# A change to a kernel

A Trainium2 kernel in Tile. Each change is traced through the code before it is run; then its result is given, and at the end why.

## The inputs

From the reference program:

~~~python
D_MODEL = 1024
BATCH = 1
SEQ = 512
DEPTH = 1
MEM_LEN = 256
HEAD_DIM = 64
CHUNK = 128
A_GROUPS = 4
A_WIDTH = D_MODEL // 2
A_GROUP_W = A_WIDTH // A_GROUPS
SWA_HEADS = 4
SWA_KV_HEADS = 2
SWA_WIDTH = SWA_HEADS * HEAD_DIM
SWA_KV_WIDTH = SWA_KV_HEADS * HEAD_DIM
WINDOW = 128
MEM_HEADS = 4
MEM_WIDTH = MEM_HEADS * HEAD_DIM
MIX_WIDTH = A_WIDTH + SWA_WIDTH + MEM_WIDTH
IN_WIDTH = 2 * A_WIDTH + SWA_WIDTH + 2 * SWA_KV_WIDTH + MEM_WIDTH + MIX_WIDTH
N_BUCKETS = 32
MAX_DISTANCE = 128
EPS = 1e-6
NEG = -1e30
CHUNK_2 = 64
Q_BLOCK = 128
N_HEADS = 16
N_KV_HEADS = 4
ROPE_DIM = HEAD_DIM // 4
ROPE_THETA = 500000.0
IDX_HEADS = 8
IDX_DIM = 64
TOPK_MAX = 256
SSD_D_INNER = 2 * D_MODEL
SSD_HEAD_DIM = 64
SSD_HEADS = SSD_D_INNER // SSD_HEAD_DIM
SSD_GROUPS = 4
SSD_STATE = 128
SSD_CONV = 4
SSD_XBC = SSD_D_INNER + 2 * SSD_GROUPS * SSD_STATE
N_EXPERT_GROUPS = 4
EXPERTS_PER_GROUP = 8
EXPERT_TOPK = 2
EXPERT_HIDDEN = 256
Q_W = N_HEADS * HEAD_DIM
IN_PROJ_W = sum(SPLITS)
def setup_inputs(seed=0):
    out = dict(first_inputs(seed))
    for name, value in second_inputs(seed + 1).items():
        if name != "x":
            out[name + "_2"] = value
    return out
def setup_inputs(seed=0):
    import zlib
    import numpy as np
    out = dict(_drawn_inputs(seed))
    spreads = {}
    factors = {'mem_norm_g': 4.134,
     'v_norm_b': 4.674,
     'attn_sinks': 4.891,
     'attn_norm_2': 2.69,
     'q_norm_2': 8.0,
     'k_norm_2': 7.108,
     'idx_k_norm_2': 5.445,
     'conv_b_2': 2.752,
     'ssd_norm_2': 3.827,
     'ffn_norm_2': 2.819,
     'b_route_group_2': 4.547,
     'b_route_expert_2': 5.974,
     'd_skip_2': 2.997}
    for name, (base, spread) in spreads.items():
        noise = np.random.default_rng([zlib.crc32(name.encode()), seed]).standard_normal(out[name].shape)
        drawn = base * np.exp(spread * noise) if base else spread * noise
        out[name] = __import__('jax').numpy.asarray(drawn.astype(out[name].dtype))
    for name, factor in factors.items():
        out[name] = (out[name] * factor).astype(out[name].dtype)
    return out
~~~

## The kernel

This version passes the check below. Parts that the changes do not touch are left out, as marked.

~~~python
from contextlib import ExitStack
from itertools import chain
import numpy as np
import concourse.bass as bass
import concourse.tile as tile
from concourse import mybir
from concourse._compat import with_exitstack
F32 = mybir.dt.float32
F32R = mybir.dt.float32r
BF16 = mybir.dt.bfloat16
I32 = mybir.dt.int32
U32 = mybir.dt.uint32
# ... lines 13 to 16 left out
P = 128
T = 512
NT = 4
# ... lines 20 to 22 left out
def run(gen):
    for _ in gen:
        pass
# ... lines 26 to 34 left out
class Ker:
# ... lines 36 to 46 left out
    def banks(self, mm, aux, acc=1):
# ... lines 48 to 51 left out
        self.ps = self.pss.enter_context(self.tc.tile_pool(name=self.nm("ps"), bufs=2, space=PSUM, reuse_waits="tile"))
    def nm(self, s):
        self.n += 1
        return f"{s}_{self.n}"
    def tb(self, dt=F32):
        t = self.big.tile([P, 1024], dt, tag="tb", name=self.nm("tb"), bufs=self.ntb)
# ... lines 58 to 79 left out
    def pmm(self):
        t = self.ps.tile([P, 512], F32, tag="mm", name=self.nm("pmm"), bufs=self.nb[0])
        return t
    def paux(self):
        self.na4 += 1
        if self.aux4 and self.na4 % 4 == 0:
            return self.pacc()
        return self.ps.tile([P, 512], F32, tag="aux", name=self.nm("paux"), bufs=self.nb[1])
    def pacc(self):
        t = self.ps.tile([P, 512], F32, tag="acc", name=self.nm("pacc"), bufs=self.nb[2])
# ... lines 90 to 99 left out
        on = self.const.tile([P, 2], BF16, name="on16")
# ... lines 101 to 111 left out
        self.ident = self.cst[:, 0:128]
# ... lines 113 to 115 left out
        self.iota1 = self.cst[:, 385:449]
# ... lines 117 to 122 left out
    def rows(self, name, pool, eng=None):
        src = self.a[name]
# ... lines 125 to 131 left out
    def rv(self, name):
        o, n, first = RV[name]
        return (self.rvt1 if first else self.rvt)[:, o:o + n]
    def wsplit(self, raw, pool_lo=False, dve_hi=False, wp=None, later=None):
        nc = self.nc
        wp, nw, tag = wp or (self.wp, self.nw, "")
        hi = wp.tile([P, 1024], F32R, tag="whi" + tag, name=self.nm("whi"), bufs=nw)
        nc.vector.tensor_copy(hi, raw) if dve_hi else nc.scalar.copy(hi, raw)
        lo = wp.tile([P, 1024], F32R, tag="wlo" + tag, name=self.nm("wlo"), bufs=nw)
# ... lines 141 to 146 left out
    def wload(self, key):
        raw = self.tb()
        src = self.a[key[0]]
# ... lines 150 to 171 left out
    def gemm_t(self, units, xh, xl, kts, done, cols=2, n=T):
# ... lines 173 to 176 left out
        for u, ks in zip(units, kts):
            hi, lo = self.wget(*u)
            w = 1024 // len(ks)
            for i, k in enumerate(ks):
                first, last = m == 0, m == nk - 1
# ... lines 182 to 191 left out
    def gemm_t2(self, us, xh, xl, dones):
        nc = self.nc
        ps = [[self.pmm(), self.pmm()] for _ in us]
        for j in range(2):
            ws = [self.wget(*u[j]) for u in us]
# ... lines 197 to 209 left out
    def gemm_th(self, us, xh, xl, done):
        nc = self.nc
        ps = [[self.pmm(), self.pmm()] for _ in us]
        ws = [[self.wget(*x, hold=True) for x in u] for u in us]
# ... lines 214 to 230 left out
    def gemm_rh(self, us, xh, xl, dones):
        nc = self.nc
        ps = [[self.pmm(), self.pmm()] for _ in us]
        ws = [[self.wget(*u[j], hold=True) for u in us] for j in range(2)]
# ... lines 235 to 251 left out
    def gemm_r2(self, us, xh, xl, dones, before=None):
        nc = self.nc
        ps = [[self.pmm(), self.pmm()] for _ in us]
        for j in range(2):
            ws = [self.wget(*u[j]) for u in us]
# ... lines 257 to 271 left out
    def gemm_r(self, units, xh, xl, done, nt=NT):
# ... lines 273 to 292 left out
        return self.tc.manual_schedule(engines=e | {nc.gpsimd.engine} if pool else e) if self.man else ExitStack()
    def split(self, src, g=None, hi=None, lo=None):
# ... lines 295 to 305 left out
    def rms_col(self, ssq, nt, n, eps=EPS, t0=0):
        nc = self.nc
        pc = self.paux()
# ... lines 309 to 325 left out
    def acc_sq(self, acc, src, first, eng=None):
# ... lines 327 to 391 left out
    def rel_bias(self):
# ... lines 393 to 397 left out
        oh = self.t2()[:nb, :384]
# ... lines 399 to 408 left out
        src = bass.AP(tensor=scr.tensor, offset=scr.offset + 127, ap=[[4 * 384 - 1, P], [384, 4], [1, 256]])
# ... lines 410 to 442 left out
    def block1(self):
# ... lines 444 to 468 left out
            def f(pr):
                for t in range(NT):
                    nc.scalar.activation(av[t][:, g * 256:(g + 1) * 256], pr[t], AF.Copy, scale=rcs[0][:, t:t + 1])
# ... lines 472 to 516 left out
            def f(ps):
                qs = [self.t2() for _ in range(2)]
                for q, p in zip(qs, ps):
                    nc.vector.tensor_tensor(q, p, rb, op=ALU.mult)
                for q in qs:
                    for j in range(2):
                        out.append(self.q_stack(q[j * 64:j * 64 + 64], j))
# ... lines 524 to 547 left out
        nc.gpsimd.tensor_tensor(g4(wtri), g4(wsp), self.tri.unsqueeze(1).to_broadcast([P, 4, P]), op=ALU.mult)
# ... lines 549 to 557 left out
        def logits(u):
# ... lines 559 to 564 left out
            for i in range(2):
# ... lines 566 to 575 left out
                hs = slice(2 * i, 2 * i + 2)
# ... lines 577 to 585 left out
            nm = self.sm([P, 4], "anm")
            nc.vector.tensor_scalar(nm, mx, -1.0, None, op0=ALU.mult)
            st[u] = [L3, wk, mx, nm]
        def expo(u):
            L3, wk, mx, nm = st[u]
# ... lines 591 to 593 left out
            if u[0] == 0:
                es = self.sm([P, 4], "aes")
# ... lines 596 to 642 left out
            def f(ps):
                us = [self.t2() for _ in range(2)]
                for u, p in zip(us, ps):
                    nc.vector.tensor_tensor(u, p, rb, op=ALU.mult)
                ss = []
                for c in range(2):
                    gi = 2 * g + c
                    pm = self.paux()
                    for t in range(NT):
                        nc.tensor.matmul(pm[:, t * P:(t + 1) * P], vc[t][:, gi * P:(gi + 1) * P],
                                         wtri[:, gi * P:(gi + 1) * P], start=True, stop=True)
                    s = self.t2()
                    nc.vector.tensor_tensor(g4(s), g4(pm), bsp[:, gi:gi + 1].to_broadcast([P, 4, P]), op=ALU.add)
                    ss.append(s)
                self.gelu2(us)
                for u, s in zip(us, ss):
                    nc.vector.scalar_tensor_tensor(s, s, 0.5, u, op0=ALU.mult, op1=ALU.mult)
                    ya.append(s)
# ... lines 661 to 663 left out
            def f(ps):
                zs = self.silu_from(ps, rbh)
                for c, z in enumerate(zs):
                    k = 2 * g + c
                    y = ya[k] if k < 4 else (ob if k < 6 else oc)[:, (k % 2) * 512:(k % 2 + 1) * 512]
                    nc.gpsimd.tensor_tensor(z, z, y, op=ALU.mult)
                for z in zs:
                    h, l = self.split(z)
                    yh.append(h)
                    yl.append(l)
            return f
        z = [self.gemm_t(u1(7 + g), hh, hl, KK, z_done(g)) for g in range(4)]
        units = [(0, n) for n in range(NT)] + [(1, n) for n in range(NT)]
# ... lines 677 to 684 left out
        for k in range(8):
            if k % 2 == 0:
                xt = self.tL() if k < 6 else self.t4()
# ... lines 688 to 693 left out
            def f(ps, ts=slice(0, T)):
                for c in range(2):
                    k = 2 * g + c
                    nc.vector.tensor_copy(os_[k][:, ts], ps[c][:, ts])
                    if g == 3 and ts.start == 0:
                        osq.append(self.t2())
                    self.acc_sq(osq[max(k - 5, 0)][:, ts], ps[c][:, ts], k in (0, 6, 7))
# ... lines 701 to 705 left out
        for h, _ in enumerate(self.gemm_th([uo(2), uo(3)], yh, yl, lambda g, p, ts: o_done(2 + g)(p, ts))):
# ... lines 707 to 748 left out
    def block2(self, hh, hl, ssq):
# ... lines 750 to 759 left out
            def f(pr):
                for t in range(NT):
                    nc.scalar.activation(dst(t), pr[t], AF.Copy, scale=r["c"][:, t:t + 1])
# ... lines 763 to 780 left out
            def f(ps):
                t_ = self.t2()
                nc.vector.tensor_tensor(t_, ps[0], rbh, op=ALU.mult)
                nc.scalar.activation(t_, t_, AF.Tanh)
                nc.scalar.dma_start(self.gd[i], t_)
# ... lines 786 to 967 left out
        units = [(kv, c, b) for kv in range(4) for c in range(2) for b in range(NT)]
        pr = prep_all()
# ... lines 970 to 979 left out
    def ssd_prep(self):
        nc, tc = self.nc, self.tc
        dtr = self.misc[:, :, 72:104]
        big = lambda n: self.c2.tile([P, NT, 32], F32, name=n)
# ... lines 984 to 1005 left out
        nw = 24 * 5
# ... lines 1007 to 1020 left out
        pr = self.paux()
# ... lines 1022 to 1056 left out
            def f(ps):
                if i == 0:
                    d["xs"], d["y"] = self.t8(), self.t8()
                self.conv_silu(ps, (4 * g + 2 * i, 4 * g + 2 * i + 1), (d["xs"][:, 2 * i], d["xs"][:, 2 * i + 1]), rb)
                for j in (2 * i, 2 * i + 1):
                    nc.scalar.activation(d["y"][:, j], d["xs"][:, j], AF.Copy, scale=self.pv("d_skip", 4 * g + j))
# ... lines 1063 to 1065 left out
            def f(ps):
                self.silu_from(ps, rbh, d["z"][2 * i:2 * i + 2])
# ... lines 1068 to 1073 left out
    def ssd_chain(self, g, need):
# ... lines 1075 to 1077 left out
        hs = slice(8 * g, 8 * g + 8)
# ... lines 1079 to 1082 left out
        def s0(c):
# ... lines 1084 to 1096 left out
            pc = self.paux()
# ... lines 1098 to 1104 left out
            if c < NT - 1:
                bt = s["bt"] = self.ms([P, P], "bt")
                nc.scalar.copy(bt, pc[:, P:2 * P])
                xe = s["xe"] = self.t2()
# ... lines 1109 to 1120 left out
        def s2(c):
# ... lines 1122 to 1124 left out
            py = self.pacc()
# ... lines 1126 to 1156 left out
        pr = self.bcast_rows(r, NT)
# ... lines 1158 to 1170 left out
            def f(ps):
                for i in range(2):
                    m = self.mB[2 * c + i]
                    if g == 0:
                        nc.scalar.copy(m, ps[i])
                    else:
                        nc.vector.tensor_tensor(m, ps[i], m, op=ALU.add)
                if then:
                    then(c)
# ... lines 1180 to 1208 left out
            def f(ps):
                for t_, p in zip(ma[2 * g:2 * g + 2], ps):
                    nc.vector.scalar_tensor_tensor(t_, t_, 1.0, p, op0=ALU.add, op1=ALU.mult)
# ... lines 1212 to 1222 left out
        for _ in range(4):
# ... lines 1224 to 1239 left out
    def block2c(self, mh, ml):
        nc, a, pool = self.nc, self.a, self.p4
        wr = pool.tile([P, 8, 36], F32, name="wr")
        nc.scalar.dma_start(wr, a["wroute"])
        grow = self.rows("ffn_row", pool)
        for k in range(8):
            nc.gpsimd.tensor_scalar(wr[:, k], wr[:, k], self.pv("ffn_g", k), None, op0=ALU.mult)
        self.hth = [self.tb(F32R) for _ in range(4)]
        self.htl = [self.tb(F32R) for _ in range(4)]
        self.ssq3 = [pool.tile([P, T], F32, name="ssq3")]
# ... lines 1250 to 1255 left out
        def done(g, ps, ts=slice(0, T)):
# ... lines 1257 to 1266 left out
        def logits(g, t0, n, ks=None):
            for k in ks or (2 * g, 2 * g + 1):
                for t in range(t0, t0 + n):
                    nc.tensor.matmul(pl[:, t * 36:(t + 1) * 36], xs[k][:, t * P:(t + 1) * P], wr[:, k],
                                     start=(k == 0 and t == 0), stop=(k == 7), skip_group_check=True)
        def rows(g, t0, n):
            for k in (2 * g, 2 * g + 1):
# ... lines 1274 to 1276 left out
                nc.scalar.copy(self.acc[:, t0:t0 + n, ks], v(pt))
                hf = self.t2()[:, :n * P]
                nc.vector.tensor_tensor(v(hf), v(pt), grow[:, ks].unsqueeze(1).to_broadcast([P, n, P]), op=ALU.mult)
                c = k % 2 * 512 + t0 * P
                c = slice(c, c + n * P)
                nc.scalar.copy(self.hth[k // 2][:, c], hf)
# ... lines 1283 to 1285 left out
        run(self.gemm_t2([uo(0), uo(1)], mh, ml, [lambda ps: done(0, ps), lambda ps: done(1, ps)]))
# ... lines 1287 to 1295 left out
                rows(2, ts.start // P, 2)
        last = []
        self.route_start()
        gt = self.gemm_th([uo(2), uo(3)], mh, ml, half)
        next(gt)
# ... lines 1301 to 1306 stand in the diff
        ts = slice(256, 512)
        pc = self.rms_sum(self.ssq3[:1], 2, False)
        with self.norm1(True):
            done(3, last, ts)
            hf = self.hf()
            v = lambda x: x.rearrange("p (t d) -> p t d", t=2)
            pts, hs, cs = {}, {}, {}
            for k in (6, 7):
                pts[k] = self.tpose([xs[k][:, t * P:(t + 1) * P] for t in (2, 3)])[:, :256]
                hs[k] = hf[:, k % 2 * 256:k % 2 * 256 + 256]
                cs[k] = slice(k % 2 * 512 + 256, k % 2 * 512 + 512)
                nc.vector.tensor_tensor(v(hs[k]), v(pts[k]), grow[:, k * P:(k + 1) * P].unsqueeze(1).to_broadcast([P, 2, P]),
# ... lines 1319 to 1321 left out
            self.rms_sum(self.ssq3[1:], 2, True, pc)
            logits(3, 2, 2, (7,))
            r = self.route(1, pc)
            next(r)
            for k in (6, 7):
                nc.scalar.copy(self.hth[3][:, cs[k]], hs[k])
                nc.gpsimd.tensor_tensor(self.htl[3][:, cs[k]], hs[k], self.hth[3][:, cs[k]], op=ALU.subtract)
            for k in (6, 7):
                nc.scalar.copy(self.acc[:, 2:4, k * P:(k + 1) * P], v(pts[k]))
            run(r)
            self.route_end()
    def route_start(self):
        pool = self.pa
        tl = lambda n, w, dt=F32: pool.tile([P, NT, w], dt, name=n)
        kp = lambda n, w: self.pa.tile([P, NT, w], F32, name=n)
        self.r = dict(lg=kp("lg", 36), gm=kp("gm", 1), v8=kp("v8", 8), ei=kp("ei", 2), oh=[kp("oh0", 32), kp("oh1", 32)],
                      eq=tl("eq", 4), gi=tl("gi", 1), em=tl("em", 32), i8=tl("i8", 8, U32), mb=tl("mb", 32, BF16),
                      mx=pool.tile([P, 2], F32, name="mx"))
    def rms_sum(self, ssq, t0, last=True, pc=None):
        first = pc is None
        if first:
            pc = self.paux()
        for i, s in enumerate(ssq):
            for t in range(2):
                self.nc.tensor.matmul(pc[:, t:t + 1], s[:, (t0 + t) * P:(t0 + t + 1) * P], self.ones[:, 0:1],
                                      start=(first and i == 0 and t == 0), stop=(last and i == len(ssq) - 1), skip_group_check=True)
        return pc
    def hf(self):
        return self.p4.tile([P, T], F32, tag="hf", name=self.nm("hf"), bufs=1)
    def route(self, h, pc):
# ... lines 1352 to 1354 left out
        lg, gm, v8, ei, eq, gi, em, i8, mb = (self.r[n][:, ts] for n in ("lg", "gm", "v8", "ei", "eq", "gi", "em", "i8", "mb"))
        oh = [o[:, ts] for o in self.r["oh"]]
        c = self.sm([P, 4], "rc")
        nc.vector.tensor_scalar(c[:, :2], pc[:, :2], 1.0 / 1024, EPS, op0=ALU.mult, op1=ALU.add)
# ... lines 1359 to 1366 left out
        nc.vector.tensor_tensor(eq, gl, gm.to_broadcast([P, 2, 4]), op=ALU.is_equal)
        nc.vector.scalar_tensor_tensor(eq, eq, -64.0, iota[:, 0:4].unsqueeze(1).to_broadcast([P, 2, 4]), op0=ALU.mult, op1=ALU.add)
        nc.vector.tensor_reduce(gi, eq, axis=AX.X, op=ALU.min)
        nc.vector.tensor_tensor(eq, eq, gi.to_broadcast([P, 2, 4]), op=ALU.not_equal)
# ... lines 1371 to 1380 left out
        nc.vector.tensor_tensor(mb, oh[0], oh[1], op=ALU.add)
# ... lines 1382 to 1391 left out
        nc.vector.tensor_tensor(self.posm[:, ts], pp[:, :64].rearrange("p (t e) -> p t e", t=2), mb, op=ALU.mult)
        nc.vector.tensor_reduce(self.r["mx"][:, h:h + 1], pp[:, 64:96], axis=AX.X, op=ALU.max)
        r8 = rc[:, :2].unsqueeze(2).to_broadcast([P, 2, 8])
        for i in (4, 5):
            w6 = self.wc[:, ts].rearrange("p t j (b e) -> p t j b e", e=6)[:, :, :, :, i]
            nc.gpsimd.tensor_copy(w6[:, :, 0], r8)
            nc.gpsimd.tensor_tensor(w6[:, :, 1], r8, w6[:, :, 0], op=ALU.subtract)
    def route_end(self):
# ... lines 1400 to 1403 left out
        pt = self.paux()
        for t in range(NT):
            nc.tensor.transpose(pt[:32, t * P:(t + 1) * P], self.posm[:, t], self.ident)
        nc.vector.tensor_copy(self.posT, pt[:32])
    def route_rest(self):
# ... lines 1409 to 1413 left out
        nc.vector.tensor_tensor(ge, r["lg"][:, :, 0:4], r["gm"].to_broadcast([P, NT, 4]), op=ALU.subtract)
# ... lines 1415 to 1425 left out
        tmp, tm2 = (pool.tile([P, 256], F32, tag="th", name=self.nm("th"), bufs=2)[:, :P].rearrange("p (t e) -> p t e", e=32)
                    for _ in range(2))
        wc = self.wc
        for j, o in enumerate((tmp, tm2)):
            nc.vector.tensor_tensor(o, r["oh"][j], w[:, :, j:j + 1].to_broadcast([P, NT, 32]), op=ALU.mult)
        nc.vector.tensor_tensor(tmp, tmp, tm2, op=ALU.add)
        w4 = wc.rearrange("p t j (b e) -> p t j b e", e=6)[:, :, :, :, 0:4]
# ... lines 1433 to 1437 left out
    def route_slots(self):
# ... lines 1439 to 1441 left out
        tmp = self.px.tile([P, 256], F32, tag="th", name=self.nm("th"), bufs=2)[:, :P].rearrange("p (t e) -> p t e", e=32)
        sl = tl("sl", 2)
        for j in range(2):
            nc.vector.tensor_tensor(tmp, r["oh"][j], self.posm, op=ALU.mult)
            nc.vector.tensor_reduce(sl[:, :, j], tmp, axis=AX.X, op=ALU.add)
        kp = lambda n, dt=F32: self.px.tile([P, NT, 2], dt, name=n)
        self.row1, self.has1 = kp("row1", I32), kp("has1")
# ... lines 1449 to 1455 stand in the diff
        nc.vector.tensor_scalar(sl[:, 0:2], sl[:, 0:2], -1.0, 1.0, op0=ALU.mult, op1=ALU.add)
        nc.vector.tensor_scalar(sl[:, 2:4], sl[:, 2:4], 64.0, None, op0=ALU.subtract)
        sf = tl("sf", 2)
        nc.vector.tensor_scalar(sf, sl, 1.0, 1.0, op0=ALU.max, op1=ALU.subtract)
        nc.vector.tensor_scalar(sf[:, 0:2], sf[:, 0:2], -1.0, 223.0, op0=ALU.mult, op1=ALU.add)
        nc.vector.tensor_scalar(sf[:, 2:4], sf[:, 2:4], 224.0, None, op0=ALU.add)
# ... lines 1462 to 1482 stand in the diff
        w = self.pg.tile([P, 4, 4], F32, tag="wcol", name=self.nm("wcol"), bufs=2)
        for i in range(8):
            q, e = divmod(i, 4)
            for h in range(2):
                o = i % 2 * 64 + h * 32
                nc.gpsimd.tensor_copy(w[o:o + 32, i // 2, 0:2], wrow[e * 32:e * 32 + 32, 2 * h + q, e:5:4 - e])
        nc.vector.tensor_scalar(w[:, :, 2], w[:, :, 1], 0.5, None, op0=ALU.mult)
        nc.vector.tensor_tensor(w[:, :, 3], w[:, :, 2], w[:, :, 0], op=ALU.mult)
        for i in range(4):
            self.wcol[4 * b + i] = w[:, i, 1:2], w[:, i, 2:3], w[:, i, 3:4]
        yield
    def slots_t(self, p):
        nc = self.nc
        sel = self.pg.tile([32, P], F32R, tag="sel2", name=self.nm("sel2"), bufs=2)
        nc.gpsimd.tensor_copy(sel.rearrange("p (e s) -> p e s", e=2),
# ... lines 1498 to 1508 stand in the diff
            for d in range(8):
                if h == 0:
                    self.xtile(xe)
# ... lines 1512 to 1518 stand in the diff
                yield
    def gather(self, oh, n, xe):
        nc = self.nc
        w = n * 32
        for d in range(8):
            self.xtile(xe)
            pg = self.paux()
            for t in range(NT):
# ... lines 1527 to 1533 stand in the diff
            yield 1
    def gate_up(self, pg, ws, xe, e, i):
        nc = self.nc
        for j in range(2):
            d = 2 * i + j
            for h, w in enumerate(ws):
                nc.tensor.matmul(pg[h * 64:h * 64 + 64], xe[d][:, e + h], w[:, j * 512:(j + 1) * 512], start=(d == 0), stop=(d == 7))
    def act_t(self, pg, r, rh, n=P):
        nc = self.nc
        th = self.pg.tile([P, 256], F32, tag="th", name=self.nm("th"), bufs=2)[:n]
        nc.scalar.activation(th, pg[:n, :256], AF.Tanh, scale=rh[:n])
        nc.vector.scalar_tensor_tensor(th, th, 1.0, pg[:n, :256], op0=ALU.add, op1=ALU.mult)
        nc.vector.scalar_tensor_tensor(th, pg[:n, 256:], r[:n], th, op0=ALU.mult, op1=ALU.mult)
        yield
        pt = self.paux()
        for k in range(2):
            nc.tensor.transpose(pt[:, k * n:(k + 1) * n], th[:, k * P:(k + 1) * P], self.ident[:n, :n])
        ac = self.pg.tile([P, 2, P], F32, tag="ac", name=self.nm("ac"), bufs=2)
        nc.scalar.copy(ac[:, :, :n], pt[:, :2 * n].rearrange("p (k s) -> p k s", k=2))
        yield ac
    def down(self, py, ws, ac, k):
        nc = self.nc
        for q in range(2):
            for h, w in enumerate(ws):
                nc.tensor.matmul(py[q][h * 64:h * 64 + 64], ac[:, k, h * 64:h * 64 + 64], w[:, q * 512:(q + 1) * 512],
                                 start=(k == 0), stop=(k == 1))
    def ytile(self, dt=F32):
        return self.pg.tile([P, 1024], dt, tag="y", name=self.nm("y"), bufs=self.ny)
    def y_store(self, p, py):
        nc = self.nc
        w = self.wcol[p][2]
        y = self.ytile()
        nc.scalar.activation(y[:, :512], py[0], AF.Copy, scale=w)
        nc.vector.tensor_scalar(y[:, 512:], py[1], w, None, op0=ALU.mult)
        nc.scalar.dma_start(self.y1d[p * P:(p + 1) * P], y)
    def y_fetch(self, t):
# ... lines 1570 to 1588 stand in the diff
        self.ys[p] = list(zip(hs, ls))
    def finish(self):
        nc = self.nc
        pos = {}
        def mm(q, t, ps, first, last):
            po = pos[q, t]
# ... lines 1595 to 1618 stand in the diff
            s = slice(q * 512, (q + 1) * 512)
            for t in range(NT):
                po = self.paux()
                ys = [(self.ohT[p], y) for p in ps for y in self.ys[p][q]]
                for n, (o, y) in enumerate(ys):
                    nc.tensor.matmul(po, o[:, t * P:(t + 1) * P], y, start=(n == 0), stop=(n == len(ys) - 1))
                a = self.acc[:, t, s]
                nc.vector.tensor_tensor(a, po, a, op=ALU.add)
                yield 1
    def mraw(self, src, i=0):
        if i < self.nraw:
            t = self.tb()
        elif i < self.nraw + 2 * self.nw:
            t = self.wp.tile([P, 1024], F32, tag=("whi", "wlo")[i % 2], name=self.nm("wr"), bufs=self.nw)
        else:
            t = self.pr.tile([P, 1024], F32, tag="rx", name=self.nm("rx"), bufs=self.nrx)
        self.nc.sync.dma_start(t, src)
        return t
    def moe_start(self):
        self.units = []
        for p in range(17):
# ... lines 1640 to 1724 stand in the diff
        sh = lambda shape, n: self.pg.tile(shape, F32, tag=n, name=self.nm(n), bufs=1)
        with tc.If(cnt > 32):
            ec = self.const.tile([P, 1], F32, name="ec")
            wb = self.const.tile([P, 1], F32, name="wb")
            nc.vector.memset(ec, 0.0)
            with tc.For_i(0, 32, 1) as e:
                nc.vector.memset(wb, 32.0)
                with tc.For_i(1, 8, 1) as w:
                    sel = sh([P, 32], "sel")
                    nc.vector.tensor_scalar(sel, self.iota[:, :32], ec, None, op0=ALU.is_equal)
                    pe, me = sh([P, NT], "pe"), sh([P, NT], "me")
                    t3 = self.pg.tile([P, 256], F32, tag="th", name=self.nm("th"), bufs=2)[:, :P].rearrange("p (t e) -> p t e", e=32)
                    sb = sel.unsqueeze(1).to_broadcast([P, NT, 32])
                    nc.vector.tensor_tensor(t3, self.posm, sb, op=ALU.mult)
                    nc.vector.tensor_reduce(pe, t3, axis=AX.X, op=ALU.add)
                    nc.vector.tensor_tensor(t3, self.r["oh"][0], self.r["oh"][1], op=ALU.add)
                    nc.vector.tensor_tensor(t3, t3, sb, op=ALU.mult)
# ... lines 1742 to 1751 stand in the diff
                    run(self.gather(oh, 1, xe))
                    we = a["we"][bass.ds(e, 1)].rearrange("e i p n -> (e i) p n")
# ... lines 1754 to 1760 stand in the diff
                        nc.vector.tensor_reduce(rs[i * 32:i * 32 + 32], pc[:32, i * 4:i * 4 + 4].rearrange("p (j e) -> p e j", j=2),
                                                axis=AX.X, op=ALU.add)
                    rh = sh([P, 2], "rh")
                    nc.vector.tensor_scalar(rh[:64], rs[:64], 0.5, None, op0=ALU.mult)
                    pg = self.pmm()
                    for i in range(4):
                        self.gate_up(pg, [self.mraw(we[i])], xe, 0, i)
                    *_, ac = self.act_t(pg, rs[:, 0:1], rh[:, 0:1], 64)
                    py = [self.pmm() for _ in range(2)]
                    for i in range(2):
                        self.down(py, [self.mraw(we[4 + i])], ac, i)
                    o = self.pg.tile([P, 1024], F32, tag="y", name=self.nm("yo"), bufs=self.ny)
                    o = o[:, :512], o[:, 512:]
                    for q in range(2):
                        nc.scalar.activation(o[q][:64], py[q][:64], AF.Copy, scale=rh[:64, 0:1])
# ... lines 1776 to 1781 left out
            for t in range(NT):
                x = self.acc[:, t]
                for j in range(2):
                    y = self.pr.tile([P, 1024], F32, tag="rx", name=self.nm("rx"), bufs=self.nrx)
# ... lines 1786 to 1789 left out
PV, RV = {}, {}
def host(inp):
    f = lambda n: np.ascontiguousarray(np.asarray(inp[n]))
    A = {}
    tt = lambda m: np.ascontiguousarray(m.T.reshape(8, P, -1).transpose(1, 0, 2))
    A["xT"] = tt(f("x")[0])
    A["memT"] = tt(f("mem")[0])
    def units(w, kk=4, cols=256):
# ... lines 1798 to 1802 left out
    A["w1"] = units(np.concatenate([av, sk, sv, sq, mq, au, z], axis=1))
    A["wm"] = units(f("w_mem_kv")[0])
    A["wo1"] = units(f("w_out")[0])
# ... lines 1806 to 1815 left out
    A["w2"] = units(np.concatenate(cols, axis=1))
    A["wg"] = units(np.concatenate([ga, gb], axis=1), 8, P)
    A["wab"] = units(f("w_attn_branch_2")[0])
    A["wsb"] = units(f("w_ssd_branch_2")[0])
    A["wo2"] = units(f("w_out_2")[0])
    wr = np.concatenate([f("w_route_group_2")[0], f("w_route_expert_2")[0]], axis=1)
    A["ffn_row"] = f("ffn_norm_2")
    A["wroute"] = np.ascontiguousarray(wr.reshape(8, P, 36).transpose(1, 0, 2))
    we = np.empty((32, 6, P, 1024), np.float32)
# ... lines 1825 to 1829 left out
    we[:, 4:] = f("w_down_2")[0].reshape(32, 2, P, 1024)
    A["we"] = we
    m = np.concatenate([ik, iw, dt, np.zeros((1024, 24), np.float32)], axis=1)
    A["w2m"] = units(m, 8, P)[0]
    inv = (np.float32(500000.0) ** (-np.arange(8, dtype=np.float32) * np.float32(2.0) / np.float32(16))).astype(np.float32)
    ang = (np.arange(T, dtype=np.float32)[:, None] * inv[None, :]).astype(np.float64)
# ... lines 1836 to 1843 left out
    ok = (dist >= 0) & (dist < 128)
    A["bmask"] = np.where(ok, 0.0, NEG)[None, :].astype(np.float32)
    A["onehot"] = ((b[None, :] == np.arange(32)[:, None]) & ok).astype(np.float32)
# ... lines 1847 to 1851 left out
    def addp(name, v):
        nonlocal off
        PV[name] = off
        m = np.ascontiguousarray(v.reshape(-1, P).T)
# ... lines 1856 to 1868 left out
    def addr(name, v, first=False):
        v = v.reshape(1, -1)
        RV[name] = (sum(r.shape[1] for r in rv[first]), v.shape[1], first)
        rv[first].append(v)
# ... lines 1873 to 1884 left out
    return A
@with_exitstack
def tile_kernel(ctx, tc, aps, out, seq=None):
    k = Ker(ctx, tc, aps, seq)
    k.setup()
# ... lines 1890 to 1900 stand in the diff
    with pool("p1", "right") as k.px:
        k.nt2, k.nt4, k.nL = 32, 2, 3
        st = k.block1()
    with ExitStack() as c2, ExitStack() as cb:
        k.c2 = c2.enter_context(pool("c2", "left"))
# ... lines 1906 to 1909 left out
        k.mB = [pb.tile([P, T], F32, name=f"mB{i}") for i in range(8)]
        k.mm = [pb.tile([P, T], F32, name=f"mm{i}") for i in range(8)]
        with pool("p3", "right") as k.px:
# ... lines 1913 to 1919 left out
            k.pa = ctx.enter_context(pool("pa", "left"))
            k.pr = ctx.enter_context(pool("pr", "left"))
            k.acc = k.pa.tile([P, NT, 1024], F32, name="acc")
            for n, dt in (("wts2", F32), ("slot2", I32)):
                setattr(k, n, k.pa.tile([P, NT, 2], dt, name=n))
            k.posm = k.pa.tile([P, NT, 32], F32, name="posm")
            k.wc = k.pa.tile([P, NT, 2, 48], F32R, name="wc")
            k.posT = k.pa.tile([32, T], F32R, name="posT")
            k.maxc = k.pa.tile([P, 1], I32, name="maxc")
# ... lines 1929 to 1931 left out
    with pool("p5", "right") as k.pg:
        k.px = k.pg
# ... lines 1934 to 1937 left out
def build(arrays, seq=None):
# ... lines 1939 to 1942 left out
    out = nc.dram_tensor("out_0_dram", (T, 1024), F32, kind="ExternalOutput").ap()
# ... lines 1944 to 1946 left out
def kernel(**inputs):
    from concourse.bass_utils import run_bass_kernel_spmd as _run
    arrays = host(inputs)
    _, seq = build(arrays)
    nc, _ = build(arrays, seq)
    r = _run(nc, [{f"in_{n}_dram": v for n, v in arrays.items()}], core_ids=[0])
    return r.results[0]["out_0_dram"].reshape(1, T, 1024)
~~~

## The check

Each version is built for the chip and then run in the instruction-level simulator with its race detector on. The run must end, and the outputs must be finite and agree with the reference within bounds. A version can fail by a data race, a semaphore race, a deadlock, NaN or inf, wrong values, a read of memory that it has not written, or a refusal by the build. The simulator fills memory that was never written with NaN and refuses most reads of bytes that still belong to an earlier tile. Tile gives a tile its slot at its first write; tiles of one tag take their slots in the order in which the code first writes them, while other ready work may be reordered; a deadlock over slots is found when the kernel is built. The race detector takes semaphore waits and drains, with what follows from them, as order. Queue order serves between TensorE's matmuls and transposes, except in the row-tile case below; on another engine it does not order a compute instruction's write after an earlier compute instruction's read, whatever the distance. It also counts as data races, when nothing orders them, two engines on one PSUM bank and 32-partition quadrant, reads included; two matmuls from different row tiles of one tiling mode into one bank and quadrant; and two Pool instructions in which different Q7 cores both read or both write the same 16 partitions, the cores being counted from each operand's start partition. A wait on an engine's compute instruction covers its earlier compute instructions. Most reads of SBUF or PSUM bytes last written under another tensor's name are refused, padding included.

## Change 1, to the kernel above

~~~diff
--- before.py
+++ after.py
@@ -1301,6 +1301,7 @@
         logits(3, 0, 2)
         for _ in self.route(0, self.rms_sum(self.ssq3, 0)):
             pass
+        self.oh0 = self.oh_half(0, 0)
         rows(3, 0, 2)
         run(gt)
         self.moe_start()
@@ -1449,7 +1450,7 @@
         rw, ok = tl("rw", 2), self.has1
         nc.vector.tensor_scalar(ok, sl, 1.0, None, op0=ALU.is_ge)
         nc.vector.scalar_tensor_tensor(ok, sl, 64.0, ok, op0=ALU.is_le, op1=ALU.mult)
-        nc.vector.scalar_tensor_tensor(ok, r["ei"], 24.0, ok, op0=ALU.is_lt, op1=ALU.mult)
+        nc.vector.scalar_tensor_tensor(ok, r["ei"], 16.0, ok, op0=ALU.is_lt, op1=ALU.mult)
         nc.vector.scalar_tensor_tensor(rw, r["ei"], 64.0, sl, op0=ALU.mult, op1=ALU.add)
         nc.vector.scalar_tensor_tensor(rw, rw, -1.0, ok, op0=ALU.add, op1=ALU.mult)
         nc.vector.tensor_copy(self.row1, rw)
@@ -1462,21 +1463,24 @@
         nc.vector.scalar_tensor_tensor(sf, r["ei"], 448.0, sf, op0=ALU.mult, op1=ALU.add)
         nc.vector.tensor_copy(self.slot2, sf)
         nc.vector.scalar_tensor_tensor(self.wts2, sl, 1.0, w, op0=ALU.is_ge, op1=ALU.mult)
+    def oh_half(self, b, h):
+        nc = self.nc
+        o = (self.pg if h else self.pa).tile([P, 2, 256], F32R, tag=f"oh{h}", name=self.nm("oh"), bufs=1)
+        i = self.iota1[:, h * 32:h * 32 + 32].unsqueeze(1).to_broadcast([P, 8, 32])
+        for t in range(2):
+            nc.vector.tensor_tensor(o[:, t].rearrange("p (e s) -> p e s", s=32), i,
+                                    self.posm[:, 2 * h + t, 8 * b:8 * b + 8].unsqueeze(2).to_broadcast([P, 8, 32]),
+                                    op=ALU.is_equal)
+        return o
     def prep(self, b):
         nc = self.nc
-        oh = self.pg.tile([P, NT, 256], F32R, tag="oh", name=self.nm("oh"), bufs=1)
-        for t in range(NT):
-            i = self.iota1[:, t // 2 * 32:t // 2 * 32 + 32]
-            nc.vector.tensor_tensor(oh[:, t].rearrange("p (e s) -> p e s", s=32),
-                                    i.unsqueeze(1).to_broadcast([P, 8, 32]),
-                                    self.posm[:, t, 8 * b:8 * b + 8].unsqueeze(2).to_broadcast([P, 8, 32]),
-                                    op=ALU.is_equal)
+        oh = self.oh_half(b, 0) if b else self.oh0, self.oh_half(b, 1)
         yield oh
         pc = self.paux()
         for q in range(2):
             for t in range(NT):
                 o = 12 * (t // 2 * 2 + q)
-                nc.tensor.matmul(pc[:, o:o + 12], oh[:, t, q * P:(q + 1) * P], self.wc[:, t, :, 12 * b + 6 * q:12 * b + 6 * q + 6],
+                nc.tensor.matmul(pc[:, o:o + 12], oh[t // 2][:, t % 2, q * P:(q + 1) * P], self.wc[:, t, :, 12 * b + 6 * q:12 * b + 6 * q + 6],
                                  start=(t % 2 == 0), stop=(t % 2 == 1))
         wrow = self.pg.tile([P, 4, 6], F32, tag="wrow", name=self.nm("wrow"), bufs=1)
         nc.vector.tensor_reduce(wrow, pc[:, :48].rearrange("p (q j e) -> p q e j", q=4, j=2), axis=AX.X, op=ALU.add)
@@ -1498,11 +1502,15 @@
                               self.ident[:32, 2 * p:2 * p + 2].unsqueeze(2).to_broadcast([32, 2, 64]))
         pt = self.paux()
         nc.tensor.matmul(pt, sel, self.posT, start=True, stop=True)
-        o = self.pg.tile([P, T], F32R, tag="ohT", name=self.nm("ohT"), bufs=self.no)
+        if p % 2 == 0:
+            self.oht = self.pg.tile([P, 2 * T], F32R, tag="ohT", name=self.nm("ohT"), bufs=self.no)
+        o = self.oht[:, p % 2 * T:p % 2 * T + T]
         nc.vector.tensor_scalar(o, pt, self.iotac, None, op0=ALU.is_equal)
         self.ohT[p] = o
     def xtile(self, xe):
-        xe.append(self.pg.tile([P, 8, 64], F32, tag="xe", name=self.nm("xe"), bufs=self.nxe))
+        if len(xe) % 2 == 0:
+            self.xt = self.pg.tile([P, 2, 8, 64], F32, tag="xe", name=self.nm("xe"), bufs=self.nxe)
+        xe.append(self.xt[:, len(xe) % 2])
     def gather_h(self, oh, xe):
         nc = self.nc
         for h in range(2):
@@ -1512,7 +1520,7 @@
                 pg = (self.pmm if d % 2 else self.paux)()[:, :256]
                 for t in (2 * h, 2 * h + 1):
                     for j, src in enumerate((self.hth, self.htl)):
-                        nc.tensor.matmul(pg, src[d // 2][:, d % 2 * 512 + t * P:d % 2 * 512 + (t + 1) * P], oh[:, t],
+                        nc.tensor.matmul(pg, src[d // 2][:, d % 2 * 512 + t * P:d % 2 * 512 + (t + 1) * P], oh[h][:, t % 2],
                                          start=(t % 2 == 0 and j == 0), stop=(t % 2 == 1 and j == 1))
                 (nc.vector.tensor_copy if h and d % 2 else nc.scalar.copy)(
                     xe[d][:, :, h * 32:h * 32 + 32], pg.rearrange("p (e s) -> p e s", s=32))
@@ -1527,7 +1535,7 @@
                 h = t // 2 * w
                 for j, src in enumerate((self.hth, self.htl)):
                     nc.tensor.matmul(pg[:, h:h + w], src[d // 2][:, d % 2 * 512 + t * P:d % 2 * 512 + (t + 1) * P],
-                                     oh[:, t, :w], start=(t % 2 == 0 and j == 0), stop=(t % 2 == 1 and j == 1))
+                                     oh[t // 2][:, t % 2, :w], start=(t % 2 == 0 and j == 0), stop=(t % 2 == 1 and j == 1))
             (nc.scalar.copy if d % 2 else nc.vector.tensor_copy)(
                 xe[d][:, :n].rearrange("p e (h s) -> p h e s", h=2),
                 pg[:, :2 * w].rearrange("p (h e s) -> p h e s", h=2, s=32))
@@ -1570,19 +1578,15 @@
         nc = self.nc
         x = self.acc[:, t]
         for j in range(2):
-            y = self.ytile()
+            y = self.pg.tile([P, 1024], F32, tag="xe", name=self.nm("yf"), bufs=self.nxe)
             nc.gpsimd.indirect_dma_start(out=y, out_offset=None, in_=self.y1d, in_offset=bass.IndirectOffsetOnAxis(
                 ap=self.row1[:, t, j:j + 1], axis=0))
             nc.vector.scalar_tensor_tensor(x, y, self.has1[:, t, j:j + 1], x, op0=ALU.mult, op1=ALU.add)
     def y_split(self, p, py):
         nc = self.nc
         w = self.wcol[p][2]
-        if p < 14:
-            q4 = [self.pg.tile([P, 512], F32R, tag="xe", name=self.nm("yq"), bufs=self.nxe) for _ in range(4)]
-            hs, ls = q4[:2], q4[2:]
-        else:
-            h, l = self.ytile(F32R), self.ytile(F32R)
-            hs, ls = ([x[:, :512], x[:, 512:]] for x in (h, l))
+        h, l = self.ytile(F32R), self.ytile(F32R)
+        hs, ls = ([x[:, :512], x[:, 512:]] for x in (h, l))
         for q in range(2):
             nc.scalar.activation(hs[q], py[q], AF.Copy, scale=w)
             nc.vector.scalar_tensor_tensor(ls[q], py[q], w, hs[q], op0=ALU.mult, op1=ALU.subtract)
@@ -1595,24 +1599,32 @@
             ys = [(self.ohT[p], y) for p in ps for y in self.ys[p][q]]
             for n, (o, y) in enumerate(ys):
                 nc.tensor.matmul(po, o[:, t * P:(t + 1) * P], y, start=(first and n == 0), stop=(last and n == len(ys) - 1))
-        fold = self.fold
-        for q in range(2):
-            for t in range(NT):
-                pos[q, t] = self.pmm() if q else self.paux()
-                if (q, t) in fold:
-                    nc.tensor.matmul(pos[q, t], self.ident, self.acc[:, t, q * 512:(q + 1) * 512], start=True, stop=False)
-                mm(q, t, (14,), (q, t) not in fold, False)
-                yield 1
-        for q in range(2):
+        def early(q, t):
+            pos[q, t] = self.pmm() if q else self.paux()
+            if (q, t) in self.fold:
+                nc.tensor.matmul(pos[q, t], self.ident, self.acc[:, t, q * 512:(q + 1) * 512], start=True, stop=False)
+            mm(q, t, (14,), (q, t) not in self.fold, False)
+        def late(q, t):
             s = slice(q * 512, (q + 1) * 512)
-            for t in range(NT):
-                mm(q, t, (15,), False, True)
-                a = self.acc[:, t, s]
-                if (q, t) in fold:
-                    nc.scalar.copy(a, pos[q, t])
-                else:
-                    nc.vector.tensor_tensor(a, pos[q, t], a, op=ALU.add)
-                nc.sync.dma_start(self.out[t][:, s], a)
+            mm(q, t, (15,), False, True)
+            a = self.acc[:, t, s]
+            if (q, t) in self.fold:
+                nc.scalar.copy(a, pos[q, t])
+            else:
+                nc.vector.tensor_tensor(a, pos[q, t], a, op=ALU.add)
+            nc.sync.dma_start(self.out[t][:, s], a)
+        for t in range(NT):
+            early(0, t)
+        yield 1
+        for t in (0, 1):
+            early(1, t)
+        for t in range(NT):
+            late(0, t)
+        for t in (0, 1):
+            late(1, t)
+        for t in (2, 3):
+            early(1, t)
+            late(1, t)
     def scatter(self, ps):
         nc = self.nc
         for q in range(2):
@@ -1640,85 +1652,101 @@
             self.units += [(e, j) for j in range(4) for e in (2 * p, 2 * p + 1) if p < 16]
             self.units += [(e, j) for j in (4, 5) for e in (2 * p - 2, 2 * p - 1) if p]
         self.mr, self.mf = {}, 0
-        for _ in range(self.nraw + self.nrx):
+        n, m = self.nraw + self.nrx, 2 * self.nw
+        self.first = [*range(self.nraw), *range(self.nraw + m, n + m), *range(self.nraw, self.nraw + m)]
+        self.extra = [("y", self.ny)] * 3 + [("xe", self.nxe)] * 4 + [("ohT", self.no)] * 2
+        self.at = {}
+        for _ in range(n):
             self.moe_fetch()
     def moe_fetch(self):
-        if self.mf < len(self.units):
-            e, i = self.units[self.mf]
-            n = self.nraw + self.nrx + 2 * self.nw
-            first = self.mf < self.nraw + self.nrx
-            k = self.mf % n
-            k = k if k < self.nraw else k + 2 * self.nw if k < self.nraw + self.nrx else k - self.nrx
-            self.mr[e, i] = self.mraw(self.a["we"][e, i], k)
+        u = self.mf
+        if u < len(self.units):
+            e, i = self.units[u]
+            n, m = len(self.first), len(self.extra)
+            if n <= u < n + m:
+                tag, bufs = self.extra[u - n]
+                t = self.pg.tile([P, 1024], F32, tag=tag, name=self.nm("wr"), bufs=bufs)
+                self.nc.sync.dma_start(t, self.a["we"][e, i])
+            else:
+                t = self.mraw(self.a["we"][e, i], self.first[(u if u < n else u - m) % n])
+            self.mr[e, i] = t
+            self.at[e, i] = n <= u < n + m
             self.mf += 1
     def moe(self):
         self.ohT, self.wcol, self.ys = {}, {}, {}
-        for _ in range(2 * self.nw):
+        with self.tc.manual_schedule(engines={self.nc.tensor.engine}):
+            self.moe_body()
+    def moe_body(self):
+        for _ in range(2 * self.nw + len(self.extra)):
             self.moe_fetch()
         pre = self.prep(0)
         oh = next(pre)
         xe, xn = [], []
-        gg = self.gather_h(oh, xe)
-        run(gg)
+        run(self.gather_h(oh, xe))
         self.route_rest()
-        run(pre)
-        at, ac, py = {}, {}, {}
-        work = []
+        at, py = {}, {}
+        gg = iter(())
         def pair(p, j):
-            ws = [self.mr.pop((2 * p + h, j)) for h in range(2)]
-            for _ in range(2):
-                self.moe_fetch()
+            es = [(2 * p + h, j) for h in range(2)]
+            ws = [self.mr.pop(e) for e in es]
+            for e in es:
+                if not self.at[e]:
+                    self.moe_fetch()
             return ws
-        def some(n):
+        def some(gen, n):
             for _ in range(n):
-                while work and next(work[0], 0) == 0:
-                    work.pop(0)
-                if not work:
-                    break
-        one = lambda f: iter([f() or 1])
+                next(gen, None)
         for p in range(17):
+            g, i = divmod(p, 4)
             if p < 16:
-                g, i = divmod(p, 4)
                 if i == 0 and p:
-                    some(100)
                     xe = xn
                 pg = self.pmm()
                 for j in range(4):
                     self.gate_up(pg, pair(p, j), xe, 2 * i, j)
+                if p == 0:
+                    run(pre)
                 at[p] = self.act_t(pg, *self.wcol[p][:2])
                 next(at[p])
                 if p == 1:
                     self.route_slots()
-                if i == 0 and g < 3:
-                    pre = self.prep(g + 1)
-                    oh = next(pre)
-                elif i == 1 and g < 3:
-                    run(pre)
-                    xn = []
-                    work.append(self.gather(oh, 8, xn))
-                if p == 14:
-                    for k in range(12, 16):
-                        self.slots_t(k)
-                if p == 15:
-                    work.append(self.scatter((12, 13)))
+            if p == 16:
+                fin = self.finish()
+                next(fin)
             if p:
-                ac[p - 1] = next(at.pop(p - 1))
-                some(3 if p < 16 else 100)
-                if p == 16:
-                    work.append(self.finish())
+                if p == 1:
+                    ac = next(at.pop(0))
                 py = [self.pmm() for _ in range(2)]
                 for k in range(2):
-                    self.down(py, pair(p - 1, 4 + k), ac[p - 1], k)
-                    if p == 16:
-                        some(2)
-                if p < 13:
+                    self.down(py, pair(p - 1, 4 + k), ac, k)
+                if p < 9:
                     self.y_store(p - 1, py)
                 else:
                     self.y_split(p - 1, py)
-                if p in (13, 14):
-                    for t in range(2):
-                        self.y_fetch(2 * (p - 13) + t)
-        some(100)
+                if p < 16:
+                    ac = next(at.pop(p))
+            if p == 16:
+                run(fin)
+                break
+            if g < 3:
+                if i == 0:
+                    pre = self.prep(g + 1)
+                    oh = next(pre)
+                elif i == 1:
+                    run(pre)
+                else:
+                    if i == 2:
+                        xn = []
+                        gg = self.gather(oh, 8, xn)
+                    some(gg, 4)
+            if p > 7 and i % 2 == 0:
+                for k in (p, p + 1):
+                    self.slots_t(k)
+            if p > 9:
+                run(self.scatter((p - 2,)))
+            if p in (12, 13):
+                for t in range(2):
+                    self.y_fetch(2 * (p - 12) + t)
     def moe_more(self):
         nc, a, tc = self.nc, self.a, self.tc
         cnt = nc.values_load(self.maxc[0:1, 0:1], min_val=0, max_val=T)
@@ -1742,10 +1770,10 @@
                     nc.vector.tensor_reduce(me, t3, axis=AX.X, op=ALU.add)
                     nc.vector.scalar_tensor_tensor(pe[:, 0:2], pe[:, 0:2], wb, me[:, 0:2], op0=ALU.add, op1=ALU.mult)
                     nc.vector.scalar_tensor_tensor(pe[:, 2:4], pe[:, 2:4], wb, me[:, 2:4], op0=ALU.subtract, op1=ALU.mult)
-                    oh = self.pg.tile([P, NT, 256], F32R, tag="oh", name=self.nm("oh"), bufs=1)
+                    oh = [(self.pg if h else self.pa).tile([P, 2, 256], F32R, tag=f"oh{h}", name=self.nm("oh"), bufs=1) for h in range(2)]
                     for h in range(2):
                         nc.vector.tensor_tensor(
-                            oh[:, 2 * h:2 * h + 2, 0:32],
+                            oh[h][:, :, 0:32],
                             self.iota1[:, 32 * h:32 * h + 32].unsqueeze(1).to_broadcast([P, 2, 32]),
                             pe[:, 2 * h:2 * h + 2].unsqueeze(2).to_broadcast([P, 2, 32]), op=ALU.is_equal)
                     xe = []
@@ -1754,7 +1782,7 @@
                     pc = self.paux()
                     for t in range(NT):
                         h = t // 2 * 4
-                        nc.tensor.matmul(pc[:32, h:h + 4], oh[:, t, 0:32], self.wc[:, t, :, 4:6],
+                        nc.tensor.matmul(pc[:32, h:h + 4], oh[t // 2][:, t % 2, 0:32], self.wc[:, t, :, 4:6],
                                          start=(t % 2 == 0), stop=(t % 2 == 1))
                     rs = sh([P, 2], "rs")
                     for i in range(2):
@@ -1890,11 +1918,11 @@
     k.out = out.rearrange("(t p) d -> t p d", p=P)
     pool = lambda n, side: tc.tile_pool(name=n, bufs=1, side=side, reuse_waits="tile")
     k.y2d = tc.dram_tile([32 * 448, 1024], F32, name="scr_y2")
-    k.y1d = tc.dram_tile([24 * 64, 1024], F32, name="scr_y1")
+    k.y1d = tc.dram_tile([16 * 64, 1024], F32, name="scr_y1")
     k.nw, k.nrw, k.n8, k.lo_dve, k.ntb, k.nraw = 4, 3, 4, 2, 13, 5
-    k.fold = [(0, 0)]
+    k.fold = [(0, 3), (1, 1)]
     k.pq = None
-    k.nrx, k.ny, k.nxe, k.no = 5, 5, 16, 4
+    k.nrx, k.ny, k.nxe, k.no = 5, 5, 8, 2
     k.man = True
     k.big = ctx.enter_context(pool("big", "left"))
     k.wp = ctx.enter_context(pool("wp", "left"))
~~~

### Trace

1. Hunks in order.
 - 1301: `self.oh0 = self.oh_half(0, 0)` after `route(0, ...)`; pool `pa`, tag `oh0`.
 - 1449: `has1` limit goes from 24 to 16 experts.
 - 1462: `oh_half` makes two [P, 2, 256] tiles, h=0 in `pa` (tag `oh0`) and h=1 in `pg` (tag `oh1`), bufs=1; `prep` uses the pair.
 - 1498: `ohT` holds two pairs per tile, and `xe` holds two d per tile.
 - 1512, 1527: operands become `oh[h][:, t % 2]`.
 - 1570: `y_fetch` takes `xe` slots; `y_split` always takes `y`.
 - 1595: `finish` reordered into early/late.
 - 1640: weights also go through `y`, `xe` and `ohT` slots; `moe` orders TensorE manually; new pair loop.
 - 1742, 1754: `moe_more` uses the split tiles.
 - 1890: `y1d` has 1024 rows; fold, `nxe`=8, `no`=2.

2. Weight stream. `first` is [0..4, 13..17, 5..12], 18 entries; `extra` has 9. `moe_start` fetches units 0..9 and `moe_body` fetches 17 more, 10..26. Units 18..20 go to `y`, 21..24 to `xe`, 25..26 to `ohT`. Unit 27 uses `first[(27-9)%18]` = `first[0]`, the slot of unit 0, whose consumption triggers it. At pair (26, 27) only 27 refetches. The consumption order (8 gate units, then 8 gate + 4 down) equals the order of `units`. This closes.

3. `xe`, 8 slots of 4096 bytes. Four weights and four tiles of `gather_h` fill it. Does the gather at p=2 wait for something later? Units 21..24 are consumed by the gates of p=2 (units 20..27), before `some(gg, 4)`. Group 2 at p=6, 7 takes the slots of group 0, last read at p=3; group 3 at p=10, 11 takes those of group 1, last read at p=7. At p=12, `y_fetch` takes the four of group 2, last read at p=11; at p=13 it can take its own earlier four once their vector adds finish. Eight `next` calls give all eight d before `xe = xn`. Closes, since slots come from a free pool.

4. `ohT`, 2 slots. Units 25 and 26 are read at p=2. Pairs (8,9) are written at p=8 and (10,11) at p=10. Pairs (12,13) at p=12 need the slot of (8,9), whose last scatter is `scatter((9,))` at p=11. Pairs (14,15) at p=14 need that of (10,11), last read at p=13. `y`, 5 slots: at p=11 pairs 9 and 10 hold four, pair 8 having been released at p=10. Both close.

5. PSUM in `finish`. `early(0, t)` takes four `paux` tiles, as the earlier `finish` also held at once. Two `pmm` for `py` and two for `early(1, 0..1)` follow, against four `pmm` held together before. `late` frees its bank before `early(1, 2)` needs one. The bank counts are in omitted lines, but no demand grows.

6. Rows. `y_store` runs for p < 9, that is pairs 0..7, 8*128 = 1024 rows, all of `y1d`. The largest `row1` is 15*64+64-1 = 1023, and a masked row is 0. Scatter covers 8..13 in the loop and 14, 15 in `finish`. No expert is lost or added twice.

7. `oh_half(0, 0)` reads `posm[:, 0:2, 0:8]`, written by `route(0)` through `self.posm[:, ts]` before it, and `iota1[:, 0:32]`. Data is present. Its slot remains: which other tile of `pa` has tag `oh0`?
 `route_start` has `kp = lambda n, w: self.pa.tile([P, NT, w], F32, name=n)` and `oh=[kp("oh0", 32), kp("oh1", 32)]`. These give no tag, so the default tag is the variable name, for which `name=n` stands in. All the `kp` and `tl` tiles come from two lambdas and live together in a pool with `bufs=1`, so the key cannot be a shared source-level name; it has to follow `n`. The old one-hot used tag `oh` in `pg` and met neither name. The new tag `f"oh{h}"` with h=0 in `self.pa` is exactly `oh0` in the same pool. For h=1 the pools differ (`pg` against `pa`), so there is no clash there.

8. Follow the shared slot, bufs=1. The first tenant is `self.r["oh"][0]`, first written in `route(0)`. The second is the tile of `oh_half(0, 0)`, whose first write is the `is_equal` on VectorE. It can have the slot only after every access to the first tenant. Those accesses include `route(1, pc)` (`oh = [o[:, ts] for o in self.r["oh"]]`), `route_rest` (`r["oh"][j]`), `route_slots` (`r["oh"][j]`, at p=1) and `moe_more` (`self.r["oh"][0]`, in the `If`).

9. Is there a cycle, or only a delay? `gather_h` multiplies with `oh[0]`, so the PE cannot start the gathers until the slot is granted. `moe_body` fixes TensorE order, so `gate_up`, `down` and the scatters stand behind those gathers. `moe_more` is in an `If` after them, a discrete scheduling unit, and its loop reuses the same slots, `xe`, `y` and even tag `oh0` itself: `(self.pg if h else self.pa).tile(..., tag=f"oh{h}", ...)`. Inside that loop a later tenant of `oh0` is written after the read of `self.r["oh"][0]`, and tenants of one tag are first written in code order. So the second tenant waits for a read in `moe_more`, while `moe_more` waits for work that reads the second tenant. The cycle does not depend on timing and is met when slots are given out.

10. Could the fault be a stale read instead? The slot is not handed over while the first tile has accessors left, so nothing is overwritten; the scheduler simply has no slot to give. The one uncertainty is the default-tag rule when `name=` is given explicitly, whose code is not printed.

11. Remaining places. Space: `xe` 16*2 KiB becomes 8*4 KiB, `ohT` 4*2 becomes 2*4, and `oh` 4 KiB becomes 2+2 KiB; growth in the earlier phase is at most 2 KiB and its total cannot be formed. `ac`: p=0 leaves `at[0]` for p=1, and afterwards each p takes its own at the end, so two slots suffice. `wcol`, bufs=2: group 2 at p=5 takes the slot of group 0, last read by `y_store(3)` at p=4. Operands of the split one-hots keep their F32R type and column counts.

12. Forecast. The streams, slot rotations, banks and row numbers close. The tag `oh0` in `pa` meets the existing routing tile of that name, live until `moe_more`, with one slot, and the new tile is needed before that. A deadlock over slots, found by the build, is expected first; the remaining doubt is the default tag.

Verdict before the run: it deadlocks (chance of passing: 25 in 100).

### Result

The version deadlocked.

~~~text
DeadlockException: Deadlock detected!
Tile rx_1978_10362 (needed by I-10363, InstDMACopy from kernel.py::1647) is waiting for a slot of tag 'rx' of pool 'pr' (bufs=5); all of that tag's slots are held by rx_1919_10088, rx_1920_10090, rx_1921_10092, rx_1922_10094, rx_1923_10096.
Tile oh_1903_9935 (needed by I-9936, InstTensorTensor from kernel.py::1471) is waiting for a slot of tag 'oh0' of pool 'pa' (bufs=1); all of that tag's slots are held by oh0_9720.
Tile tb_1973_10344 (needed by I-10345, InstDMACopy from kernel.py::1647) is waiting for a slot of tag 'tb' of pool 'big' (bufs=13); all of that tag's slots are held by tb_1829_9504, tb_1830_9505, tb_1831_9506, tb_1832_9507, tb_1833_9508, tb_1834_9509, tb_1835_9510, tb_1836_9511, tb_1914_10078, tb_1915_10080, tb_1916_10082, tb_1917_10084, tb_1918_10086.
Tile wr_1990_10425 (needed by I-10426, InstDMACopy from kernel.py::1647) is waiting for a slot of tag 'wlo' of pool 'wp' (bufs=4); all of that tag's slots are held by wr_1932_10180, wr_1934_10184, wr_1936_10188, wr_1938_10192.
Tile wr_1991_10427 (needed by I-10428, InstDMACopy from kernel.py::1647) is waiting for a slot of tag 'whi' of pool 'wp' (bufs=4); all of that tag's slots are held by wr_1933_10182, wr_1935_10186, wr_1937_10190, wr_1939_10194.
Tile sel2_2221_11394 (needed by I-11395, InstTensorCopy from kernel.py::1501) is waiting for a slot of tag 'sel2' of pool 'p5' (bufs=2); all of that tag's slots are held by sel2_2167_11179, sel2_2170_11185.
Tile oh_1986_10413 (needed by I-10414, InstTensorTensor from kernel.py::1471) is waiting for a slot of tag 'oh1' of pool 'p5' (bufs=1); all of that tag's slots are held by oh_1949_10214.
If the tiles on a line above must be live at the same time, raise bufs= for their tag or give some of them another tag.
  line 1978, in kernel: _, seq = build(arrays)
  line 1972, in build: with tile.TileContext(nc, schedule_with_timeline_sim=True) as tc:
~~~

## Trying a fix

Steps 7 to 9 found it: `oh_1903_9935` waits for the one slot of `oh0` in `pa`, held by `oh0_9720`, the routing tile that `moe_more` still reads. The repair needs a tag of its own at both printed places of `tag=f"oh{h}"`.

~~~diff
--- before.py
+++ after.py
@@ -1466,5 +1466,5 @@
     def oh_half(self, b, h):
         nc = self.nc
-        o = (self.pg if h else self.pa).tile([P, 2, 256], F32R, tag=f"oh{h}", name=self.nm("oh"), bufs=1)
+        o = (self.pg if h else self.pa).tile([P, 2, 256], F32R, tag=f"ohh{h}", name=self.nm("oh"), bufs=1)
         i = self.iota1[:, h * 32:h * 32 + 32].unsqueeze(1).to_broadcast([P, 8, 32])
         for t in range(2):
@@ -1771,5 +1771,5 @@
                     nc.vector.scalar_tensor_tensor(pe[:, 0:2], pe[:, 0:2], wb, me[:, 0:2], op0=ALU.add, op1=ALU.mult)
                     nc.vector.scalar_tensor_tensor(pe[:, 2:4], pe[:, 2:4], wb, me[:, 2:4], op0=ALU.subtract, op1=ALU.mult)
-                    oh = [(self.pg if h else self.pa).tile([P, 2, 256], F32R, tag=f"oh{h}", name=self.nm("oh"), bufs=1) for h in range(2)]
+                    oh = [(self.pg if h else self.pa).tile([P, 2, 256], F32R, tag=f"ohh{h}", name=self.nm("oh"), bufs=1) for h in range(2)]
                     for h in range(2):
                         nc.vector.tensor_tensor(
~~~

The one-hot halves no longer wait for the routing tile, so `gather_h` can start and the weight slots behind it turn over. In `pa` the tag `oh0` shrinks to 512 bytes and `ohh0` takes 2 KiB, a growth of 512 bytes per partition over the failing version. The SBUF total rests on left-out lines, and a later fault in the new pair loop may have been hidden. The rotations recounted from the printed lines close, so a pass is the likelier outcome. Chance of passing: 77 in 100.

The patched version passed the check.

The run confirms that the collision of `oh0` was the fault and that the total in SBUF fits; the patched version was not run on a chip. The patch cures the fault and gives up no part of the change; it costs 512 bytes per partition. Whether the inputs take the branch `tc.If(cnt > 32)` is not shown, so the renamed line in `moe_more` is built but not proven by its values.

## Why change 1 failed

The rule is the builder's: tiles of one tag in one pool share its `bufs` slots, and a tile made with no tag lies under its name, as the message confirms for `kp("oh0", 32)`. With one slot, the later tile gets it only after the last use of the earlier one. Before the change the one-hot lay in `pg` under `oh`, apart from the routing tiles of `pa`.

On a chip. The build stops while the instructions are being ordered, so no program exists and nothing reaches a chip.

The trace in hindsight. Steps 7 to 9 decided it; the default tag was a guess in steps 7 and 10, and the holder `oh0_9720` settles it. The scatter range of step 6 holds: `p > 9` with `scatter((p - 2,))` for p = 10 to 15 gives 8..13, and `y_split` for pair 8 comes at p=9. The `wcol` rotation of step 11 holds too: `run(pre)` at p=5 (i=1 of g=1) belongs to `prep(2)`, after `y_store(3)` at p=4.

The bank counts of step 5 and the space of step 11 rest on left-out lines. The first message did not settle the `xe`, `ohT` and `y` rotations of steps 3 and 4; the patched version keeps them as the change wrote them and passes.

To carry over. When a change gives a new tile a tag in an existing pool, compare that tag with the names of the pool's untagged tiles as well as with its tags, and see how long the tile already there is read.
